# A change to a kernel

A Trainium2 kernel in raw Bass. Each change is traced through the code before it is run; then its result is given, and at the end why.

## The inputs

From the reference program:

~~~python
D_MODEL = 1024
BATCH = 1
SEQ = 2048
DEPTH = 1
CTX_LEN = 256
GRID_W = 64
D_INNER = 2 * D_MODEL
W_POOL = D_INNER // 2
W_SSD = D_INNER - W_POOL
POOL_WINDOWS = (2, 4, 8, 16)
N_POOL_GROUPS = len(POOL_WINDOWS)
POOL_GROUP_W = W_POOL // N_POOL_GROUPS
SSD_HEADDIM = 64
SSD_HEADS = W_SSD // SSD_HEADDIM
SSD_GROUPS = 4
SSD_HEADS_PER_GROUP = SSD_HEADS // SSD_GROUPS
D_STATE = 128
D_CONV = 4
CONV_LEFT = D_CONV // 2
CHUNK = 128
N_DIR = 2
GN = SSD_GROUPS * D_STATE
CONV_DIM = W_SSD + 2 * GN
OFF_POOL_Z = W_POOL
OFF_SSD_Z = 2 * W_POOL
OFF_XBC = 2 * W_POOL + W_SSD
OFF_DT = OFF_XBC + CONV_DIM
PROJ_DIM = OFF_DT + N_DIR * SSD_HEADS
EPS = 1e-6
_first_inputs = first_inputs
_narrow_inputs = first_inputs
CHUNK_2 = 64
D_MIX = D_MODEL
D_LRU = D_MIX // 2
D_ATTN = D_MIX - D_LRU
HEAD_DIM = 64
N_ATTN_HEADS = D_ATTN // HEAD_DIM
LRU_BLOCKS = 8
LRU_BLOCK_W = D_LRU // LRU_BLOCKS
CONV_W = 4
LRU_C = 8.0
Q_BLOCK = 128
N_IN = 2 * D_LRU + 4 * D_ATTN + N_ATTN_HEADS
def setup_inputs(seed=0):
    out = dict(first_inputs(seed))
    for name, value in second_inputs(seed + 1).items():
        if name != "x":
            out[name + "_2"] = value
    return out
def setup_inputs(seed=0):
    import zlib
    import numpy as np
    out = dict(_drawn_inputs(seed))
    spreads = {}
    factors = {'conv_b': 8.0, 'd_skip': 8.0, 'ssd_norm_w': 2.71, 'b_gate_a_2': 3.339}
    for name, (base, spread) in spreads.items():
        noise = np.random.default_rng([zlib.crc32(name.encode()), seed]).standard_normal(out[name].shape)
        drawn = base * np.exp(spread * noise) if base else spread * noise
        out[name] = __import__('jax').numpy.asarray(drawn.astype(out[name].dtype))
    for name, factor in factors.items():
        out[name] = (out[name] * factor).astype(out[name].dtype)
    return out
~~~

## The kernel

This version passes the check below. Parts that the changes do not touch are left out, as marked.

~~~python
from contextlib import ExitStack, contextmanager
import numpy as np
import concourse.bass as bass
from concourse import mybir
ALU = mybir.AluOpType
ACT = mybir.ActivationFunctionType
AX_X = mybir.AxisListType.X
F32 = mybir.dt.float32
F32R = mybir.dt.float32r
P = 128
D = 1024
KT = D // P
SEQ, CTX = 2048, 256
TOK = SEQ + CTX
LT, CT = SEQ // P, CTX // P
TT = LT + CT
CH = 512
NCH = SEQ // CH
EPS = 1e-6
W_HALF = 1024
HEADS, GROUPS, HPG, HD, NS = 16, 4, 4, 64, 128
NDH = 2 * HEADS
WINDOWS = (2, 4, 8, 16)
GRID_R, GRID_C = 32, 64
# ... lines 25 to 35 left out
        self.sem, self.base, self.local = sem, 0, 0
# ... lines 37 to 45 left out
        before = self.base + self.local
# ... lines 47 to 52 left out
class Kit:
    def __init__(self, nc):
        self.nc, self.in_use = nc, []
    def sbuf(self, ctx, name, shape, dt=F32):
        return ctx.enter_context(self.nc.sbuf_tensor(name, shape, dt))
    def psum(self, ctx, name, shape):
        return ctx.enter_context(self.nc.psum_tensor(name, shape, F32))
    def sem(self, name):
        self.in_use.append(self.nc.alloc_semaphore(name))
        return self.in_use[-1]
# ... lines 63 to 72 left out
        sb = lambda *args: kit.sbuf(ctx, *args)
# ... lines 74 to 322 left out
        self.turned, self.stored, self.func, self.scale, self.width = turned, stored, func, scale, width
# ... lines 324 to 327 left out
    def num(self, back=0):
        b = self.b0 - back
        return b if self.i is None else b + 2 * self.i
    def at(self, table, d=0):
        first = table[self.b0 + d]
        if self.i is None:
            return first
        rate = table[self.b0 + d + 2] - first
        for k in range(self.turns):
            assert table[self.b0 + d + 2 * k] == first + rate * k, (self.b0, d, k)
        return first + rate * self.i
RAW_W = 2 + SEQ + 3 + CTX + 1
CTX_AT = SEQ + 3
def project(nc, kit, a, s, name, kinds, plan, xT, w_dram, conv, has_ctx):
# ... lines 342 to 359 left out
    with ExitStack() as ctx:
        sb = lambda *args: kit.sbuf(ctx, *args)
# ... lines 362 to 389 left out
        def walk(eng, body, per=None):
# ... lines 391 to 403 left out
        with nc.Block() as block:
# ... lines 405 to 434 left out
                def body(w):
                    load_w(w, 2)
                    if kind_of[w.b0].how == "pool" and (w.b0 - kind_of[w.b0].first) % 2 == 0:
                        wait(sp, pool_ok, w.at(T_pool))
                        grp = (w.num() - kind_of[w.b0].first)
                        g0 = (w.b0 - kind_of[w.b0].first) // 2
                        g = g0 if w.i is None else g0 + w.i
                        if g0 == 0:
                            wait(sp, tok_out, 16 * T_tok[w.b0])
                        sp.dma_start(inv, a["inv_count"][g:g + 1, :].partition_broadcast(P) if isinstance(g, int)
                                     else a["inv_count"][bass.ds(g, 1), :].partition_broadcast(P)).then_inc(inv_in, 16)
                    if w.b0 >= 1:
                        stores(Where(w.b0 - 1, w.i, w.turns))
# ... lines 448 to 456 left out
            def _(act):
# ... lines 458 to 470 left out
                def body(w):
# ... lines 472 to 475 left out
                    for c in range(kd.chunks):
                        act.wait_ge(ch_ok, w.at(T_ch) + c + 1)
                        cols, width = chunk_cols(c)
# ... lines 479 to 495 left out
                        if kd.how == "conv":
                            at = conv.left + c * CH if c < NCH else conv.left + CTX_AT
# ... lines 498 to 500 left out
                        else:
                            at = c * CH if c < NCH else CTX_AT
                            act.activation(direct[n][:, at:at + width], src, kd.func,
                                           scale=kd.scale).then_inc(ev_ok, 1)
# ... lines 505 to 511 left out
            def _(v):
# ... lines 513 to 528 left out
                def step(ins):
                    dve.mark(ins)
                    v.wait_ge(dve.sem, dve.value)
                def conv_block(w):
# ... lines 533 to 535 left out
                    bias = conv.tab[:, bass.ds(conv.b_at + m, 1)] if w.i is not None \
# ... lines 537 to 547 left out
                def pool_block(w):
# ... lines 549 to 567 left out
                    rows = spans(box, u, GRID_R, lambda x, i, j: x[:, i:j, :])
# ... lines 569 to 573 left out
                def body(w):
                    kd = kind_of[w.b0]
                    low(w, 1)
                    if w.b0 >= 1:
                        read_groups(Where(w.b0 - 1, w.i, w.turns))
                    if kd.how == "conv":
                        conv_block(w)
                    if kd.how == "pool":
                        pool_block(w)
# ... lines 583 to 600 left out
            def _(pe):
                def turn(w, groups):
                    kd, n = kind_of[w.b0], w.b0 % 2
                    src = act_b if kd.how == "conv" else direct[n]
                    for g in groups:
                        if g == groups[0]:
                            if kd.how == "conv":
                                pe.wait_ge(silu_ok, w.at(T_conv, 1))
                            else:
                                pe.wait_ge(ev_ok, w.at(T_ch, 1))
                        wait(pe, te_ok, w.at(T_gr) + max(0, g - 2))
# ... lines 612 to 614 left out
                def body(w):
# ... lines 616 to 618 left out
                    for c in range(kd.chunks):
                        cols, width = chunk_cols(c)
                        if before is not None:
                            pe.wait_ge(ev_ok, w.at(T_ch, -1) + min(c, before.chunks - 1) + 1)
# ... lines 623 to 656 left out
def softplus(v, step, exp, out, x, t):
# ... lines 658 to 666 left out
    step(v.scalar_tensor_tensor(t[2], t[2], 1.0, t[0], ALU.add, ALU.mult))
    step(v.tensor_scalar(t[0], x, 0.0, None, ALU.max))
    step(v.scalar_tensor_tensor(out, t[2], 2.0, t[0], ALU.mult, ALU.add))
def ssd_decays(nc, kit, a, s, r):
    F = TT * NDH
    with ExitStack() as ctx:
        sb = lambda *args: kit.sbuf(ctx, *args)
        bias, alog = sb("dt_bias_row", [P, NDH]), sb("a_log_row", [P, NDH])
        xr, adt, tot = sb("dt_raw", [P, TT, NDH]), sb("adt", [P, TT, NDH]), sb("acum_end", [P, TT, NDH])
# ... lines 676 to 681 stand in the diff
        psE = kit.psum(ctx, "psE", [P, 2, 512])
        k = kit
# ... lines 684 to 690 stand in the diff
            def _(sp):
                for dst, src in ((bias[:], a["dt_bias"].partition_broadcast(P)), (alog[:], a["a_log"].partition_broadcast(P)),
                                 (xr[:], a["dt_tok"].rearrange("(t p) c -> p t c", p=P)),
                                 (sel[0][:], a["sel_last"]), (sel[1][:], a["sel_first"]),
# ... lines 695 to 705 stand in the diff
                act.activation(alog[:], alog[:], ACT.Exp).then_inc(e_done, 1)
                act.wait_ge(ek_ok, 1)
                act.activation(t[0][:], t[0][:], ACT.Exp).then_inc(e_done, 1)
                act.wait_ge(ac_ok, 4)
                act.activation(r.eac[:], r.acum[:], ACT.Exp).then_inc(e_done, 1)
                act.wait_ge(ek_ok, 2)
                act.activation(r.wst[:], t[0][:], ACT.Exp).then_inc(e_done, 1)
                act.activation(r.cdec[:], tot[:], ACT.Exp).then_inc(e_done, 1)
            @block.vector
            def _(v):
                def step(ins):
                    dve.mark(ins)
                    v.wait_ge(dve.sem, dve.value)
# ... lines 719 to 721 left out
                v.wait_ge(ld, 128)
# ... lines 723 to 735 left out
                v.tensor_tensor_scan(sums[:, 0, :], keepm[0][:], rows[:, 0, :], 0.0, ALU.mult, ALU.add).then_inc(scan_ok, 1)
                v.tensor_tensor_scan(sums[:, 1, ::-1], keepm[1][:, ::-1], rows[:, 1, ::-1], 0.0, ALU.mult,
                                     ALU.add).then_inc(scan_ok, 1)
                for d in range(2):
                    v.wait_ge(back_ok, d + 1)
                    v.tensor_copy(r.acum[:, :, d * HEADS:(d + 1) * HEADS],
                                  psB[:, d, 0:TT * HEADS].rearrange("p (t h) -> p t h", h=HEADS)).then_inc(ac_ok, 1)
                for d in range(2):
# ... lines 744 to 749 stand in the diff
                v.wait_ge(e_done, 4)
                v.tensor_tensor(r.wst[:], r.wst[:], r.dt[:], ALU.mult)
            @block.tensor
            def _(pe):
                pe.wait_ge(adt_ok, 1)
                for d in range(2):
                    for g in range(5):
                        q = 5 * d + g
# ... lines 758 to 762 left out
                for d in range(2):
                    pe.wait_ge(scan_ok, d + 1)
# ... lines 765 to 768 left out
                for d in range(2):
                    pe.wait_ge(ac_ok, d + 1)
                    pe.matmul(psE[:, d, 0:TT * HEADS].rearrange("p (t h) -> p t h", h=HEADS), sel[d][:],
                              r.acum[:, :, d * HEADS:(d + 1) * HEADS], start=True, stop=True).then_inc(end_ok, 1)
def heads_of(row):
    return row.unsqueeze(2).to_broadcast([P, HEADS, HD])
def by_head(t):
    return t.rearrange("p (h d) -> p h d", d=HD)
def ssd_states(nc, kit, a, s, r):
    STEPS = 19
    with ExitStack() as ctx:
        sb = lambda *args: kit.sbuf(ctx, *args)
        xs = [sb(f"st_xs{n}", [P, W_HALF]) for n in range(2)]
        bt = [sb(f"st_b{n}", [P, GROUPS * NS]) for n in range(2)]
        xw = [sb(f"st_xw{n}", [P, W_HALF]) for n in range(2)]
        mid = sb("st_mid", [P, W_HALF])
        psS = [kit.psum(ctx, f"psS{n}", [P, W_HALF]) for n in range(2)]
        k = kit
        ld = [k.sem(f"st_loaded{n}") for n in range(2)]
        zero_ok, xw_ok, s_ok, h_ok = (k.sem(f"st_{n}") for n in ("zeroed", "weighted", "summed", "state_ready"))
# ... lines 789 to 797 left out
        def walk(eng, body, count=0, tally=None):
# ... lines 799 to 810 left out
        with nc.Block() as block:
            @block.sync
            def _(sp):
                def load(j, n):
                    c = chunk(j)
                    if not isinstance(j, int) or j >= 2:
                        sp.wait_ge(s_ok, j - 1)
                    sp.dma_start(xs[n][:], tok(a["xs_tok"], c)).then_inc(ld[n], 16)
                    sp.dma_start(bt[n][:], tok(a["b_tok"], c)).then_inc(ld[n], 16)
# ... lines 820 to 827 left out
            def _(g):
                def body(j, half, n):
                    d = 0 if isinstance(j, int) and j >= 17 else 1
                    c = chunk(j)
                    weight = heads_of(one(r.wst, c)[:, d * HEADS:(d + 1) * HEADS])
                    g.wait_ge(ld[n], 32 * (half + 1))
                    if not isinstance(j, int) or j >= 2:
                        g.wait_ge(s_ok, j - 1)
                    g.tensor_tensor(by_head(xw[n][:]), by_head(xs[n][:]), weight, ALU.mult).then_inc(xw_ok, 1)
                walk(g, body)
            @block.tensor
            def _(pe):
                def body(j, half, n):
                    pe.wait_ge(xw_ok, j + 1)
                    if not isinstance(j, int) or j >= 2:
                        pe.wait_ge(h_ok, j - 1)
                    for grp in range(GROUPS):
                        mm = pe.matmul(psS[n][:, grp * 256:(grp + 1) * 256], bt[n][:, grp * NS:(grp + 1) * NS],
                                       xw[n][:, grp * 256:(grp + 1) * 256], start=True, stop=True)
                    mm.then_inc(s_ok, 1)
                walk(pe, body)
            @block.vector
            def _(v):
                v.memset(r.hb[:, 17, :], 0.0).then_inc(zero_ok, 1)
                v.memset(r.hf[0][:], 0.0).then_inc(zero_ok, 1)
                v.wait_ge(zero_ok, 2)
                def body(j, half, n):
                    c = chunk(j)
                    if isinstance(j, int) and j >= 17:
                        src, dst, d = r.hf[j - 17][:], r.hf[18 - j][:], 0
                    else:
                        src, dst, d = r.hb[:, c, :], r.hb[:, c - 1, :], 1
                    decay = heads_of(one(r.cdec, c)[:, d * HEADS:(d + 1) * HEADS])
                    v.wait_ge(s_ok, j + 1)
                    dve.mark(v.tensor_tensor(by_head(mid[:]), by_head(src), decay, ALU.mult))
                    v.wait_ge(dve.sem, dve.value)
                    v.tensor_tensor(dst, mid[:], psS[n][:], ALU.add).then_inc(h_ok, 1)
                    v.wait_ge(h_ok, j + 1)
                walk(v, body, 1, dve)
def ssd_outputs(nc, kit, a, s, r):
# ... lines 868 to 892 stand in the diff
            return t[c * P:(c + 1) * P, :] if isinstance(c, int) else t[bass.ds(c * P, P), :]
        def cols(t, c):
            t = t.rearrange("g n l -> n g l")
            return t[:, :, c * P:(c + 1) * P] if isinstance(c, int) else t[:, :, bass.ds(c * P, P)]
        def part(t, c, d):
            return t[:, c, d * HEADS:(d + 1) * HEADS]
# ... lines 899 to 1013 stand in the diff
                    pe.wait_ge(S["xw_ok"], c + 1)
                    if not first:
# ... lines 1016 to 1029 stand in the diff
                        pe.wait_ge(S["g_ok"], c)
                    offset(n, r.hf[n]).then_inc(S["off_f_ok"], 1)
                    pe.wait_ge(S["m_ok"], 2 * c + 2)
                    pe.wait_ge(S["xd_ok"], 3 * c + 3)
                    for q in range(2):
# ... lines 1035 to 1048 stand in the diff
                    early(2 * i + 2, i + 1, 0)
# ... lines 1050 to 1056 stand in the diff
        r = Names()
        r.dt, r.acum, r.eac, r.wst, r.cdec = (sb("ssd_" + n, [P, TT, NDH]) for n in ("dt", "acum", "eac", "wst", "cdec"))
        r.dskip = sb("ssd_dskip", [P, HEADS])
        ssd_decays(nc, kit, a, s, r)
        r.hb = sb("ssd_hb", [P, LT + 2, W_HALF])
        r.hf = [sb(f"ssd_hf{n}", [P, W_HALF]) for n in range(2)]
        ssd_states(nc, kit, a, s, r)
        ssd_outputs(nc, kit, a, s, r)
def walk_tiles(eng, body, tally=None, per=0):
# ... lines 1066 to 1084 left out
def mix_out(nc, kit, a, s):
    MT = 2 * KT
    with ExitStack() as ctx:
        sb = lambda *args: kit.sbuf(ctx, *args)
# ... lines 1089 to 1106 left out
        S = k.sems("m_", ("rows_in", "scaled", "w_hi_ok", "w_lo_ok", "ssq", "root4", "gs", "yp", "hi_p", "hi_g", "lo_p", "lo_g",
                  "pool", "turn_g", "turn_h", "half", "r", "sq", "root", "x1", "mv", "root2", "hn", "ev_a", "ev_v",
                  "d_in", "zp_in", "g_in", "x_in", "x1_out", "h2_out", "sum_ok"))
        p_in = [k.sem(f"m_piece_loaded{n}") for n in range(4)]
        dve = Tally(k.sem("m_dve_chain"))
        with nc.Block() as block:
            @block.sync
            def _(sp):
# ... lines 1115 to 1122 left out
                def load(t):
# ... lines 1124 to 1131 left out
                    sp.dma_start(g[:], rows_at(a["g_tok"], t)).then_inc(S["g_in"], 16)
# ... lines 1133 to 1135 left out
                def body(t, n):
                    if not ends(t) and not (isinstance(t, int) and t == LT - 2):
                        load(t + 2)
                    sp.wait_ge(S["x1"], t + 1)
                    if not ends(t):
                        sp.dma_start(xt[:], rows_at(a["x"], t + 1)).then_inc(S["x_in"], 16)
                    sp.dma_start(rows_at(a["x1"], t), rt[:]).then_inc(S["x1_out"], 16)
# ... lines 1143 to 1158 left out
            def _(act):
                for q in range(MT):
                    v_at = V_PSCALE + q if q < KT else V_SNORM + q - KT
                    act.wait_ge(S["scaled"], q + 1)
                    act.activation(w_hi[:, q, :], piece[q % 4][:], ACT.Copy,
                                   scale=s.cols1[:, v_at:v_at + 1]).then_inc(S["w_hi_ok"], 1)
                def squares(t):
# ... lines 1166 to 1173 left out
                    act.activation(st4[:, 1, :], st4[:, 0, :], ACT.Sqrt, scale=1.0 / 256,
                                   bias=s.eps[:, 0:1]).then_inc(S["root4"], 1)
# ... lines 1176 to 1182 left out
                def evacuate(t):
# ... lines 1184 to 1186 left out
                    for q in range(KT // 2):
                        ins = act.activation(tiles(h2t)[:, q, :], psH[:, q, :], ACT.Identity,
                                             scale=s.mod2[:, 1, q:q + 1], bias=s.mod2[:, 0, q:q + 1])
                    ins.then_inc(S["ev_a"], 1)
                def body(t, n):
                    if not ends(t):
                        squares(t + 1)
                        highs(t + 1, 1 - n)
                    if not starts(t):
                        evacuate(t - 1)
                    act.wait_ge(S["r"], 2 * (t + 1))
                    for q in range(2):
                        ins = act.activation(hn[:, q * CH:(q + 1) * CH], rt[:, q * CH:(q + 1) * CH], ACT.Square,
                                             accum_out=st1[:, q:q + 1])
                        ins.then_inc(S["sq"], 1)
                    act.wait_ge(S["sum_ok"], t + 1)
                    act.activation(st1[:, 3:4], st1[:, 2:3], ACT.Sqrt, scale=1.0 / D, bias=s.eps[:, 0:1]).then_inc(S["root"], 1)
                    act.wait_ge(S["mv"], t + 1)
                    act.activation(st1[:, 5:6], mv[:, 1:2], ACT.Sqrt, bias=s.eps[:, 1:2]).then_inc(S["root2"], 1)
# ... lines 1206 to 1211 left out
                def step(ins):
                    dve.mark(ins)
                    v.wait_ge(dve.sem, dve.value)
# ... lines 1215 to 1289 left out
            def _(pe):
                def front(t, n):
# ... lines 1292 to 1323 left out
                def body(t, n):
                    half(t, n, 0)
                    if not ends(t):
                        front(t + 1, 1 - n)
                    if not starts(t):
                        turned_norm(t - 1)
                    half(t, n, 1)
# ... lines 1331 to 1335 left out
def split_h2(nc, kit, a, hT):
    hi, lo = hT
    with ExitStack() as ctx:
        h = [kit.sbuf(ctx, f"h2_raw{n}", [P, SEQ]) for n in range(2)]
        ld = [kit.sem(f"h2_loaded{n}") for n in range(2)]
# ... lines 1341 to 1373 left out
def lru(nc, kit, a, s):
    NT = W2 // P
    with ExitStack() as ctx:
        sb = lambda *args: kit.sbuf(ctx, *args)
        xc, rr, ii, rt, zr = (sb(f"l_{n}", [P, NT, SEQ]) for n in ("xc", "gate_a", "gate_x", "root", "zr"))
        inv = [sb(f"l_inv{n}", [P, SEQ]) for n in range(2)]
        dec = [sb(f"l_decay{n}", [P, SEQ]) for n in range(2)]
# ... lines 1381 to 1383 left out
        ones = sb("l_ones", [P, 2])
# ... lines 1385 to 1388 left out
        S = k.sems("l_", ("w_zero", "w_in", "gate", "sig", "ask", "exp", "halfc", "tanh", "root", "ix", "u", "h",
                          "sq", "hz", "out", "sum", "rms"))
        x_in, z_in = [k.sem(f"l_x_loaded{n}") for n in range(NT)], k.sem("l_z_loaded")
# ... lines 1392 to 1455 left out
                def step(ins):
                    dve.mark(ins)
                    v.wait_ge(dve.sem, dve.value)
# ... lines 1459 to 1483 left out
        sb = lambda *args: kit.sbuf(ctx, *args)
# ... lines 1485 to 1487 left out
        rows, one, sums = sb("f_rows", [NH2, SEQ]), sb("f_ones", [NH2, SEQ]), sb("f_sums", [NH2, SEQ])
        whole = sb("f_scaled", [NH2, SEQ])
        parts = [sb(f"f_part{n}", [NH2, SEQ], F32R) for n in range(2)]
        S = kit.sems("f_", ("fl_in", "ask", "exp", "soft", "soft_out", "rows_in", "sums", "out"))
# ... lines 1492 to 1511 left out
                def step(ins):
                    dve.mark(ins)
                    v.wait_ge(dve.sem, dve.value)
# ... lines 1515 to 1525 left out
                v.tensor_copy(parts[0][:], whole[:]).then_inc(S["sums"], 1)
                v.wait_ge(S["sums"], 1)
                v.tensor_tensor(parts[1][:], whole[:], parts[0][:].bitcast(F32), ALU.subtract).then_inc(S["sums"], 1)
def attention(nc, kit, a, s, y):
    VD, QT = HD2 + 1, SEQ // P
# ... lines 1531 to 1539 left out
    with ExitStack() as ctx:
        sb = lambda *args: kit.sbuf(ctx, *args)
        rk, rq = sb("t_k_raw", [P, SEQ]), sb("t_q_raw", [P, SEQ])
        KA, QA = ([sb(f"t_{m}{n}", [P, SEQ], F32R) for n in range(2)] for m in ("KA", "QA"))
        KB, QB = ([sb(f"t_{m}{n}", [KB_ROWS, SEQ], F32R) for n in range(2)] for m in ("KB", "QB"))
# ... lines 1545 to 1548 left out
        causal, full = sb("t_causal", [P, 2, P]), sb("t_full", [P, P])
        ident_r, mask_q, mask_k = sb("t_ident", [P, P], F32R), sb("t_mask_q", [P, P], F32R), sb("t_mask_k", [P, 2 * P], F32R)
# ... lines 1551 to 1553 left out
        psS = [kit.psum(ctx, f"t_psS{n}", [P, 2, CH]) for n in range(2)]
        psO = kit.psum(ctx, "t_psO", [VD, CH])
        psX = kit.psum(ctx, "t_psX", [P, CH])
        turned_y = psX[:, 0:4 * VD].rearrange("p (t d) -> p t d", d=VD)
        S = kit.sems("t_", ("tables_in", "ready", "raw_in", "act_split", "dve_split", "first", "first_read", "max",
                            "x_turned", "x_read", "logits", "prob", "pv", "out_read", "spare"))
        row_in = [kit.sem(f"t_rows_loaded{n}") for n in range(2)]
# ... lines 1561 to 1569 left out
        with nc.Block() as block:
# ... lines 1571 to 1589 left out
                def rows(h, n):
                    g.dma_start(KM[n][HD2:HD2 + 2, :], a["forget"][h]).then_inc(row_in[n], 16)
                    g.dma_start(KB[n][HD2:HD2 + 2, :], a["forget"][h]).then_inc(row_in[n], 16)
                    g.dma_start(va[n][:, :, 0:HD2], heads_v[h]).then_inc(row_in[n], 16)
# ... lines 1594 to 1716 left out
            def _(v):
                def step(ins):
                    dve.mark(ins)
                    v.wait_ge(dve.sem, dve.value)
                def split(h, n, k):
                    cols = slice(k % 2 * (SEQ // 2), (k % 2 + 1) * (SEQ // 2))
# ... lines 1723 to 1787 left out
                v.tensor_copy(mask_k[:, 0:P], full[:]).then_inc(S["ready"], 1)
# ... lines 1789 to 1800 left out
def out2(nc, kit, a, s, y):
    NT = W2 // P
    with ExitStack() as ctx:
        sb = lambda *args: kit.sbuf(ctx, *args)
        w_hi, w_lo = sb("o_w_hi", [P, 2 * NT, D], F32R), sb("o_w_lo", [P, 2 * NT, D], F32R)
        gate, gain, bias = (sb(f"o_{n}", [P, D]) for n in ("gate", "gain", "bias"))
# ... lines 1807 to 1816 left out
        bn, mv, st = sb("o_bn", [P, 2, 6]), sb("o_mv", [P, 2]), sb("o_st", [P, 2])
        psA, psR = (kit.psum(ctx, f"o_ps{n}", [P, 2, CH]) for n in "AR")
        psG = [kit.psum(ctx, f"o_psG{n}", [P, NT, P]) for n in range(2)]
        S = kit.sems("o_", ("rows_in", "scaled", "w_hi", "w_lo", "za_in", "za", "sq", "root", "ya", "turn", "hi_r",
                            "hi_a", "lo_r", "lo_a", "prod", "res", "mv", "root2", "norm", "y"))
# ... lines 1822 to 1824 left out
        half = LT // 2
        def walk(eng, body, tally=None, per=0):
# ... lines 1827 to 1838 left out
        def late(t):
            return not isinstance(t, int) or t >= 2
        with nc.Block() as block:
# ... lines 1842 to 1855 left out
                def body(t, i, n):
                    sp.wait_ge(S["y"], t + 1)
                    sp.dma_start(rows_at(a["out"], t), x[n][:]).then_inc(out[n], 16)
                    if not isinstance(t, int) or t < LT - 2:
                        sp.wait_ge(out[n], 16 * (i + 1))
                        load(t + 2, n)
# ... lines 1862 to 1867 left out
                def body(t, i, n):
                    g.wait_ge(S["norm"], t + 1)
                    g.tensor_tensor(x[n][:], x[n][:], bias[:], ALU.add).then_inc(S["y"], 1)
# ... lines 1871 to 1873 left out
            def _(act):
                for q in range(2 * NT):
                    v_at = V2_NLRU + q
                    act.wait_ge(S["scaled"], q + 1)
                    act.activation(w_hi[:, q, :], piece[q % 2][:], ACT.Copy,
                                   scale=s.cols2[:, v_at:v_at + 1]).then_inc(S["w_hi"], 1)
# ... lines 1880 to 1894 left out
                def body(t, i, n):
                    if not ends(t):
                        highs(t + 1, i + n, 1 - n)
                    act.wait_ge(S["mv"], t + 1)
                    act.activation(st[:, 0:1], mv[:, 1:2], ACT.Sqrt, bias=s.eps[:, 1:2]).then_inc(S["root2"], 1)
# ... lines 1900 to 1903 left out
                def step(ins):
                    dve.mark(ins)
                    v.wait_ge(dve.sem, dve.value)
# ... lines 1907 to 1968 left out
                def body(t, i, n):
                    if not ends(t):
                        turn(t + 1, 1 - n)
                    pe.wait_ge(S["lo_r"], t + 1)
                    pe.wait_ge(S["lo_a"], t + 1)
                    if not starts(t):
                        pe.wait_ge(S["res"], t)
                    for m, acc in enumerate((psR, psA)):
                        for h in range(2):
                            for q in range(m * NT, (m + 1) * NT):
                                for j, (yy, w) in enumerate(((yh, w_hi), (yh, w_lo), (yl, w_hi))):
                                    mm = pe.matmul(acc[:, h, :], yy[n][:, q, :], w[:, q, h * CH:(h + 1) * CH],
                                                   start=(q == m * NT and j == 0), stop=(q == (m + 1) * NT - 1 and j == 2))
                        mm.then_inc(S["prod"], 1)
# ... lines 1983 to 1985 left out
def packed(inputs):
    i = {k: np.asarray(v) for k, v in inputs.items()}
    tiles = lambda v: np.ascontiguousarray(v.reshape(-1, P).T)
    def rows(w):
        return w.reshape(-1, P, w.shape[1]).transpose(1, 0, 2)
# ... lines 1991 to 2010 left out
    upper = (r[:, None] <= r[None, :]).astype(f)
    return {
        "x": i["x"][0], "ctx": i["ctx"][0], "cols1": cols1, "cols2": cols2, "ident": np.eye(P, dtype=f),
        "c3": np.ascontiguousarray(c3.reshape(KT, P, 3).transpose(1, 0, 2)),
        "wada": blocks(wada, 256), "gate_bias": np.concatenate([i["b_ada"][0, 2 * D:], i["b_ada_2"][0, 2 * D:]]).reshape(8, 256),
        "w_in": blocks(w_in, P), "w_in_2": blocks(w_in_2, P), "inv_count": inv,
        "sel_last": np.outer(r == P - 1, np.ones(P)).astype(f), "sel_first": np.outer(r == 0, np.ones(P)).astype(f),
        "keep_fwd": np.tile((np.arange(TOK) % P != 0).astype(f), (HEADS, 1)),
# ... lines 2019 to 2024 stand in the diff
        "pool_w": np.ascontiguousarray(i["pool_w"][0].reshape(4, 2, P, 256).transpose(2, 0, 1, 3)),
        "w_out": np.ascontiguousarray(rows(i["w_out"][0])), "final_norm": i["final_norm_w"].reshape(1, D),
        "b_fgate": np.repeat(i["b_fgate_2"][0], P // NH2).reshape(P, 1),
        "w_gate_a": i["w_gate_a_2"][0], "w_gate_x": i["w_gate_x_2"][0],
        "w_out_2": np.ascontiguousarray(rows(i["w_out_2"][0])),
        "ln_gain": i["ln_gain_2"][0].reshape(1, D), "ln_bias": i["ln_bias_2"][0].reshape(1, D),
    }
# ... lines 2032 to 2038 stand in the diff
def tables(nc, kit, a, s):
    ok = kit.sem("tables_loaded")
    with nc.Block() as block:
        @block.sync
        def _(sp):
            for dst, src in ((s.cols1, a["cols1"]), (s.cols2, a["cols2"]), (s.ident, a["ident"])):
                sp.dma_start(dst[:], src).then_inc(ok, 16)
            sp.wait_ge(ok, 48)
# ... lines 2047 to 2051 left out
    kit, s = Kit(nc), Names()
    with ExitStack() as keep:
        s.cols1, s.cols2 = kit.sbuf(keep, "cols1", [P, P]), kit.sbuf(keep, "cols2", [P, 64])
        s.ident = kit.sbuf(keep, "ident", [P, P])
# ... lines 2056 to 2087 left out
~~~

## The check

Each version is built for the chip and then run in the instruction-level simulator with its race detector on. The run must end, and the outputs must be finite and agree with the reference within bounds. A version can fail by a data race, a semaphore race, a deadlock, NaN or inf, wrong values, a read of memory that it has not written, or a refusal by the build. The simulator fills memory that was never written with NaN and refuses most reads of bytes that still belong to an earlier tile.

## Change 1, to the kernel above

~~~diff
--- before.py
+++ after.py
@@ -676,6 +676,7 @@
         t = [sb(f"sp_tmp{n}", [P, TT, NDH]) for n in range(3)]
         sel = [sb(f"sel_{n}", [P, P]) for n in ("last", "first")]
         rows, sums = sb("adt_rows", [HEADS, 2, TOK]), sb("acum_rows_sb", [HEADS, 2, TOK])
+        parts = [sb(f"acum_part{n}", [HEADS, 2, TOK], F32R) for n in range(2)]
         keepm = [sb(f"chunk_keep{n}", [HEADS, TOK]) for n in range(2)]
         psA = [kit.psum(ctx, f"psA{n}", [HEADS, 4, P]) for n in range(2)]
         psB = kit.psum(ctx, "psB", [P, 2, 512])
@@ -684,7 +685,7 @@
         ld, ek_ok, e_done = k.sem("d_loaded"), k.sem("d_exp_asked"), k.sem("d_exp_done")
         adt_ok, tr_ok, rd_ok = k.sem("d_adt_ready"), k.sem("d_rows_turned"), k.sem("d_rows_read")
         scan_ok, back_ok, ac_ok, end_ok = (k.sem(n) for n in ("d_scanned", "d_sums_turned", "d_acum_ready", "d_ends_ready"))
-        st = k.sem("d_rows_stored")
+        st, part_ok = k.sem("d_rows_stored"), k.sem("d_part_ready")
         dve = Tally(k.sem("d_dve_chain"))
         with nc.Block() as block:
             @block.sync
@@ -695,11 +696,12 @@
                                  (keepm[0][:], a["keep_fwd"]), (keepm[1][:], a["keep_bwd"]),
                                  (r.dskip[:], a["d_skip"].partition_broadcast(P))):
                     sp.dma_start(dst, src).then_inc(ld, 16)
-                sp.wait_ge(scan_ok, 2)
-                for d in range(2):
-                    sp.dma_start(a["acum_rows"][:, d * HEADS:(d + 1) * HEADS, :].rearrange("t h l -> h t l"),
-                                 sums[:, d].rearrange("h (t l) -> h t l", l=P)).then_inc(st, 16)
-                sp.wait_ge(st, 32)
+                for m in range(2):
+                    sp.wait_ge(part_ok, m + 1)
+                    for d in range(2):
+                        sp.dma_start(a["acum_rows"][m, :, d * HEADS:(d + 1) * HEADS, :].rearrange("t h l -> h t l"),
+                                     parts[m][:, d].rearrange("h (t l) -> h t l", l=P).bitcast(F32)).then_inc(st, 16)
+                sp.wait_ge(st, 64)
             @block.scalar
             def _(act):
                 act.wait_ge(ld, 128)
@@ -744,6 +746,10 @@
                     v.wait_ge(end_ok, d + 1)
                     v.tensor_copy(tot[:, :, d * HEADS:(d + 1) * HEADS],
                                   psE[:, d, 0:TT * HEADS].rearrange("p (t h) -> p t h", h=HEADS)).then_inc(ac_ok, 1)
+                v.wait_ge(scan_ok, 2)
+                v.tensor_copy(parts[0][:], sums[:]).then_inc(part_ok, 1)
+                v.wait_ge(part_ok, 1)
+                v.tensor_tensor(parts[1][:], sums[:], parts[0][:].bitcast(F32), ALU.subtract).then_inc(part_ok, 1)
                 v.wait_ge(ac_ok, 4)
                 step(v.tensor_tensor(t[0][:], tot[:], r.acum[:], ALU.subtract))
                 v.nop().then_inc(ek_ok, 1)
@@ -868,25 +874,27 @@
     with ExitStack() as ctx:
         sb = lambda *args: kit.sbuf(ctx, *args)
         two = lambda name, shape: [sb(f"{name}{n}", shape) for n in range(2)]
-        rowb, xs, bt, zt = two("y_decay", [P, NDH, P]), two("y_xs", [P, W_HALF]), two("y_b", [P, 512]), two("y_z", [P, W_HALF])
+        dec, xs, bt, zt = two("y_decay", [P, NDH, P]), two("y_xs", [P, W_HALF]), two("y_b", [P, 512]), sb("y_z", [P, W_HALF])
+        seg_r, seg_l = sb("y_seg_r", [10, NDH * P], F32R), sb("y_seg_l", [10, 8, P], F32R)
         bT, cT = two("y_bT", [P, GROUPS, P]), two("y_cT", [P, GROUPS, P])
         xd = two("y_xd", [P, 2, W_HALF])
-        xw, xk = two("y_xw", [P, W_HALF]), sb("y_xskip", [P, W_HALF])
-        cbm = two("y_cb", [P, 2, GROUPS, P])
-        y, t2 = two("y_out", [P, W_HALF]), sb("y_t2", [P, W_HALF])
-        mid = sb("y_mid", [P, W_HALF])
-        tri = sb("y_masks", [P, 2, P])
+        xw, xk = sb("y_xw", [P, W_HALF]), sb("y_xskip", [P, W_HALF])
+        cb = two("y_cb", [P, GROUPS, P])
+        y, tmp = sb("y_out", [P, W_HALF]), sb("y_tmp", [P, W_HALF])
+        tri, tri_r = sb("y_masks", [P, 2, P]), sb("y_masks_r", [P, 2, P], F32R)
+        ident_r = sb("y_ident", [P, P], F32R)
         psCB = kit.psum(ctx, "psCB", [P, GROUPS, P])
+        psE = kit.psum(ctx, "psSeg", [P, 4, P])
         psS = kit.psum(ctx, "psSt", [P, W_HALF])
         psY = kit.psum(ctx, "psY", [P, W_HALF])
         psO = kit.psum(ctx, "psO", [P, W_HALF])
         k = kit
-        names = ("xw_ok", "xd_ok", "cb_ok", "cbm_ok", "s_ok", "h_ok", "segf_ok", "expf_ok", "expb_ok", "m_ok",
-                 "off_f_ok", "off_b_ok", "t1_ok", "t2_ok", "yd_ok", "g_ok", "relu_ok")
+        names = ("xw_ok", "xd_ok", "cb_ok", "cbm_ok", "s_ok", "h_ok", "seg_ok", "exp_ok", "m_ok", "ready",
+                 "off_f_ok", "off_b_ok", "t1_ok", "t2_ok", "yd_ok", "g_ok")
         S = k.sems("y_", names)
         ld = [k.sem(f"y_loaded{n}") for n in range(2)]
-        st = [k.sem(f"y_stored{n}") for n in range(2)]
-        mk_in = k.sem("y_masks_loaded")
+        st, z_in = k.sem("y_stored"), k.sem("y_z_loaded")
+        mk_in, const_in, row_in = k.sem("y_masks_loaded"), k.sem("y_seg_constants_loaded"), k.sem("y_seg_rows_loaded")
         dve = Tally(k.sem("y_dve_chain"))
         NC = LT
         def tokens(t, c):
@@ -899,115 +907,134 @@
         with nc.Block() as block:
             @block.sync
             def _(sp):
-                sp.dma_start(tri[:, 0], a["upper"]).then_inc(mk_in, 16)
-                sp.dma_start(tri[:, 1], a["lower"]).then_inc(mk_in, 16)
+                sp.dma_start(tri[:, 0], a["causal_turned"]).then_inc(mk_in, 16)
+                sp.dma_start(tri[:, 1], a["causal"]).then_inc(mk_in, 16)
                 def load(c, n):
-                    row = a["acum_rows"][c:c + 1] if isinstance(c, int) else a["acum_rows"][bass.ds(c, 1)]
-                    sp.dma_start(rowb[n][:].rearrange("p h l -> p (h l)"),
-                                 row.rearrange("o h l -> o (h l)").partition_broadcast(P)).then_inc(ld[n], 16)
                     for dst, src in ((xs[n][:], tokens(a["xs_tok"], c)), (bt[n][:], tokens(a["b_tok"], c)),
-                                     (zt[n][:], tokens(a["z_tok"], c)), (bT[n][:], cols(a["bT"], c)), (cT[n][:], cols(a["cT"], c))):
+                                     (bT[n][:], cols(a["bT"], c)), (cT[n][:], cols(a["cT"], c))):
                         sp.dma_start(dst, src).then_inc(ld[n], 16)
-                def store(c, n):
+                def store(c, n, last=False):
                     sp.wait_ge(S["g_ok"], c + 1)
-                    sp.dma_start(tokens(a["g_tok"], c), y[n][:]).then_inc(st[n], 16)
+                    sp.dma_start(tokens(a["g_tok"], c), y[:]).then_inc(st, 16)
+                    if not last:
+                        sp.dma_start(zt[:], tokens(a["z_tok"], c + 1)).then_inc(z_in, 16)
                 load(0, 0)
+                sp.dma_start(zt[:], tokens(a["z_tok"], 0)).then_inc(z_in, 16)
                 load(1, 1)
                 with sp.Fori(0, NC // 2 - 1) as i:
                     for n in range(2):
                         store(2 * i + n, n)
                         load(2 * i + n + 2, n)
                 for n in range(2):
-                    store(NC - 2 + n, n)
-                for n in range(2):
-                    sp.wait_ge(st[n], 16 * NC // 2)
+                    store(NC - 2 + n, n, n == 1)
+                sp.wait_ge(st, 16 * NC)
             @block.gpsimd
             def _(g):
-                with g.Fori(0, NC // 2) as i:
+                def rows(c):
+                    at = (lambda m: a["acum_rows"][m, c]) if isinstance(c, int) else \
+                        (lambda m: a["acum_rows"][m, bass.ds(c, 1)].rearrange("o h l -> (o h) l"))
+                    for m in range(2):
+                        g.dma_start(seg_r[m:m + 1, :].rearrange("o (h l) -> o h l", l=P),
+                                    at(m).rearrange("(o h) l -> o h l", o=1)).then_inc(row_in, 16)
+                        g.dma_start(seg_l[2 + 4 * m:6 + 4 * m], at(m).rearrange("(q j) l -> j q l", j=4)).then_inc(row_in, 16)
+                def body(c, half, n, last):
+                    g.wait_ge(ld[n], 64 * (half + 1))
+                    if not isinstance(c, int) or c > 0:
+                        g.wait_ge(S["s_ok"], c)
+                    g.tensor_tensor(by_head(xw[:]), by_head(xs[n][:]), heads_of(part(r.wst, c, 0)),
+                                    ALU.mult).then_inc(S["xw_ok"], 1)
+                    for d in range(2):
+                        g.tensor_tensor(by_head(xd[n][:, d, :]), by_head(xs[n][:]), heads_of(part(r.dt, c, d)),
+                                        ALU.mult).then_inc(S["xd_ok"], 1)
+                    if not isinstance(c, int) or c > 0:
+                        g.wait_ge(S["t1_ok"], c)
+                    g.tensor_tensor(by_head(xk[:]), by_head(xs[n][:]), heads_of(r.dskip[:]),
+                                    ALU.mult).then_inc(S["xd_ok"], 1)
+                    if isinstance(c, int) and c == 0:
+                        g.wait_ge(S["seg_ok"], 8)
+                    if not last:
+                        rows(c + 1)
+                g.dma_start(seg_r[:], a["seg_r"]).then_inc(const_in, 16)
+                g.dma_start(seg_l[:], a["seg_l"]).then_inc(const_in, 16)
+                g.wait_ge(const_in, 32)
+                rows(0)
+                for n in range(2):
+                    body(n, 0, n, False)
+                with g.Fori(1, NC // 2 - 1) as i:
                     for n in range(2):
-                        c = 2 * i + n
-                        g.wait_ge(ld[n], 96 * (i + 1))
-                        g.tensor_tensor(by_head(xw[n][:]), by_head(xs[n][:]), heads_of(part(r.wst, c, 0)),
-                                        ALU.mult).then_inc(S["xw_ok"], 1)
-                        for d in range(2):
-                            g.tensor_tensor(by_head(xd[n][:, d, :]), by_head(xs[n][:]), heads_of(part(r.dt, c, d)),
-                                            ALU.mult).then_inc(S["xd_ok"], 1)
-                        g.wait_ge(S["t1_ok"], c)
-                        g.tensor_tensor(by_head(xk[:]), by_head(xs[n][:]), heads_of(r.dskip[:]),
-                                        ALU.mult).then_inc(S["xd_ok"], 1)
+                        body(2 * i + n, i, n, False)
+                for n in range(2):
+                    body(NC - 2 + n, NC // 2 - 1, n, n == 1)
             @block.scalar
             def _(act):
-                with act.Fori(0, NC // 2) as i:
+                def body(c, half, n):
+                    for q in range(8):
+                        act.wait_ge(S["seg_ok"], 8 * c + q + 1)
+                        if q == 0 and (not isinstance(c, int) or c > 1):
+                            act.wait_ge(S["yd_ok"], c - 1)
+                        act.activation(dec[n][:, 4 * q:4 * q + 4, :], psE[:], ACT.Exp).then_inc(S["exp_ok"], 1)
+                for n in range(2):
+                    body(n, 0, n)
+                with act.Fori(1, NC // 2) as i:
                     for n in range(2):
-                        c = 2 * i + n
-                        act.wait_ge(ld[n], 96 * (i + 1))
-                        for h in range(HEADS, NDH):
-                            ins = act.activation(rowb[n][:, h, :], rowb[n][:, h, :], ACT.Relu, scale=-1.0,
-                                                 bias=r.acum[:, c, h:h + 1])
-                        ins.then_inc(S["relu_ok"], 1)
-                        act.wait_ge(S["relu_ok"], c + 1)
-                        act.activation(rowb[n][:, HEADS:NDH, :], rowb[n][:, HEADS:NDH, :], ACT.Exp,
-                                       scale=-1.0).then_inc(S["expb_ok"], 1)
-                        act.wait_ge(S["segf_ok"], c + 1)
-                        act.activation(rowb[n][:, 0:HEADS, :], rowb[n][:, 0:HEADS, :], ACT.Exp).then_inc(S["expf_ok"], 1)
+                        body(2 * i + n, i, n)
             @block.vector
             def _(v):
                 def step(ins):
                     dve.mark(ins)
                     v.wait_ge(dve.sem, dve.value)
                 def front(c, half, n):
-                    v.wait_ge(ld[n], 96 * (half + 1))
-                    for h in range(HEADS):
-                        ins = v.tensor_scalar(rowb[n][:, h, :], rowb[n][:, h, :], r.acum[:, c, h:h + 1], 0.0,
-                                              ALU.subtract, ALU.min)
-                    ins.then_inc(S["segf_ok"], 1)
                     v.wait_ge(S["cb_ok"], c + 1)
-                    for d in range(2):
-                        ins = v.tensor_tensor(cbm[n][:, d], psCB[:], tri[:, d].unsqueeze(1).to_broadcast([P, GROUPS, P]),
-                                              ALU.mult)
-                        ins.then_inc(S["cbm_ok"], 1)
+                    v.tensor_copy(cb[n][:], psCB[:]).then_inc(S["cbm_ok"], 1)
                     if not isinstance(c, int) or c > 0:
                         v.wait_ge(S["h_ok"], c)
-                    step(v.tensor_tensor(by_head(mid[:]), by_head(r.hf[n][:]), heads_of(part(r.cdec, c, 0)), ALU.mult))
+                    step(v.tensor_tensor(by_head(tmp[:]), by_head(r.hf[n][:]), heads_of(part(r.cdec, c, 0)), ALU.mult))
                     v.wait_ge(S["s_ok"], c + 1)
                     if not isinstance(c, int) or c > 0:
                         v.wait_ge(S["off_f_ok"], c)
-                    v.tensor_tensor(r.hf[1 - n][:], mid[:], psS[:], ALU.add).then_inc(S["h_ok"], 1)
-                    for d, e in enumerate((S["expf_ok"], S["expb_ok"])):
-                        v.wait_ge(e, c + 1)
-                        v.wait_ge(S["cbm_ok"], 2 * c + d + 1)
-                        m = rowb[n][:, d * HEADS:(d + 1) * HEADS, :].rearrange("p (g q) l -> p g q l", g=GROUPS)
-                        v.tensor_tensor(m, m, cbm[n][:, d].unsqueeze(2).to_broadcast([P, GROUPS, HPG, P]),
+                    v.tensor_tensor(r.hf[1 - n][:], tmp[:], psS[:], ALU.add).then_inc(S["h_ok"], 1)
+                def products(c, n):
+                    v.wait_ge(S["cbm_ok"], c + 1)
+                    for d in range(2):
+                        v.wait_ge(S["exp_ok"], 8 * c + 4 * d + 4)
+                        m = dec[n][:, d * HEADS:(d + 1) * HEADS, :].rearrange("p (g q) l -> p g q l", g=GROUPS)
+                        v.tensor_tensor(m, m, cb[n][:].unsqueeze(2).to_broadcast([P, GROUPS, HPG, P]),
                                         ALU.mult).then_inc(S["m_ok"], 1)
                 def back(c, half, n):
                     v.wait_ge(S["off_f_ok"], c + 1)
-                    if not isinstance(half, int) or half > 0:
-                        v.wait_ge(st[n], 16 * half)
-                    step(v.tensor_tensor(by_head(y[n][:]), by_head(psO[:]), heads_of(part(r.eac, c, 0)), ALU.mult))
+                    if not isinstance(c, int) or c > 0:
+                        v.wait_ge(st, 16 * c)
+                    step(v.tensor_tensor(by_head(y[:]), by_head(psO[:]), heads_of(part(r.eac, c, 0)), ALU.mult))
                     v.wait_ge(S["yd_ok"], c + 1)
-                    v.tensor_tensor(y[n][:], y[n][:], psY[:], ALU.add).then_inc(S["t1_ok"], 1)
+                    v.tensor_tensor(y[:], y[:], psY[:], ALU.add).then_inc(S["t1_ok"], 1)
                     v.wait_ge(S["off_b_ok"], c + 1)
-                    step(v.tensor_tensor(by_head(t2[:]), by_head(psO[:]), heads_of(part(r.eac, c, 1)), ALU.mult))
-                    step(v.tensor_tensor(y[n][:], y[n][:], t2[:], ALU.add))
-                    v.tensor_tensor(y[n][:], y[n][:], zt[n][:], ALU.mult).then_inc(S["g_ok"], 1)
+                    v.wait_ge(S["h_ok"], c + 1)
+                    step(v.tensor_tensor(by_head(tmp[:]), by_head(psO[:]), heads_of(part(r.eac, c, 1)), ALU.mult))
+                    step(v.tensor_tensor(y[:], y[:], tmp[:], ALU.add))
+                    v.wait_ge(z_in, 16 * (c + 1))
+                    v.tensor_tensor(y[:], y[:], zt[:], ALU.mult).then_inc(S["g_ok"], 1)
                 v.wait_ge(mk_in, 32)
+                v.tensor_copy(tri_r[:], tri[:]).then_inc(S["ready"], 1)
+                v.tensor_copy(ident_r[:], s.ident[:]).then_inc(S["ready"], 1)
                 front(0, 0, 0)
+                products(0, 0)
                 front(1, 0, 1)
                 back(0, 0, 0)
+                products(1, 1)
                 with v.Fori(1, NC // 2) as i:
                     with dve.turn(i - 1, 8, NC // 2 - 1):
-                        front(2 * i, i, 0)
-                        back(2 * i - 1, i - 1, 1)
-                        front(2 * i + 1, i, 1)
-                        back(2 * i, i, 0)
+                        for n in range(2):
+                            front(2 * i + n, i, n)
+                            back(2 * i + n - 1, i, 1 - n)
+                            products(2 * i + n, n)
                 back(NC - 1, NC // 2 - 1, 1)
             @block.tensor
             def _(pe):
                 def early(c, half, n):
-                    pe.wait_ge(ld[n], 96 * (half + 1))
+                    pe.wait_ge(ld[n], 64 * (half + 1))
                     first = isinstance(c, int) and c == 0
                     if not first:
-                        pe.wait_ge(S["cbm_ok"], 2 * c)
+                        pe.wait_ge(S["cbm_ok"], c)
                     for g in range(GROUPS):
                         mm = pe.matmul(psCB[:, g, :], bT[n][:, g, :], cT[n][:, g, :], start=True, stop=True)
                     mm.then_inc(S["cb_ok"], 1)
@@ -1016,14 +1043,23 @@
                         pe.wait_ge(S["h_ok"], c)
                     for g in range(GROUPS):
                         mm = pe.matmul(psS[:, g * 256:(g + 1) * 256], bt[n][:, g * NS:(g + 1) * NS],
-                                       xw[n][:, g * 256:(g + 1) * 256], start=True, stop=True)
+                                       xw[:, g * 256:(g + 1) * 256], start=True, stop=True)
                     mm.then_inc(S["s_ok"], 1)
                 def offset(c, state):
                     for g in range(GROUPS):
                         mm = pe.matmul(psO[:, g * 256:(g + 1) * 256], cT[c][:, g, :], state[:, g * 256:(g + 1) * 256],
                                        start=True, stop=True)
                     return mm
-                def late(c, n):
+                def exponents(c, q):
+                    if q == 0:
+                        pe.wait_ge(row_in, 64 * (c + 1))
+                    if not isinstance(c, int) or c > 0 or q > 0:
+                        pe.wait_ge(S["exp_ok"], 8 * c + q)
+                    out = psE[:].rearrange("p h l -> p (h l)")
+                    pe.matmul(out, seg_l[:, q, :], seg_r[:, q * CH:(q + 1) * CH], start=True, stop=False)
+                    pe.matmul(psE[:], ident_r[:], tri_r[:, q // 4].unsqueeze(1).to_broadcast([P, 4, P]), start=False,
+                              stop=True).then_inc(S["seg_ok"], 1)
+                def late(c, n, last=False):
                     first = isinstance(c, int) and c == 0
                     if not first:
                         pe.wait_ge(S["h_ok"], c)
@@ -1035,14 +1071,19 @@
                         pe.matmul(psY[:, q * CH:(q + 1) * CH], s.ident[:], xk[:, q * CH:(q + 1) * CH],
                                   start=True, stop=False, skip_group_check=True)
                         for h in range(8 * q, 8 * q + 8):
+                            if not last and h % 2 == 0:
+                                exponents(c + 1, h // 2)
                             for d in range(2):
-                                mm = pe.matmul(psY[:, h * HD:(h + 1) * HD], rowb[n][:, d * HEADS + h, :],
+                                mm = pe.matmul(psY[:, h * HD:(h + 1) * HD], dec[n][:, d * HEADS + h, :],
                                                xd[n][:, d, h * HD:(h + 1) * HD], start=False,
                                                stop=(h == 8 * q + 7 and d == 1), skip_group_check=True)
                     mm.then_inc(S["yd_ok"], 1)
                     pe.wait_ge(S["t1_ok"], c + 1)
                     offset(n, r.hb[:, c, :]).then_inc(S["off_b_ok"], 1)
+                pe.wait_ge(S["ready"], 2)
                 early(0, 0, 0)
+                for q in range(8):
+                    exponents(0, q)
                 with pe.Fori(0, NC // 2 - 1) as i:
                     early(2 * i + 1, i, 1)
                     late(2 * i, 0)
@@ -1050,7 +1091,7 @@
                     late(2 * i + 1, 1)
                 early(NC - 1, NC // 2 - 1, 1)
                 late(NC - 2, 0)
-                late(NC - 1, 1)
+                late(NC - 1, 1, True)
 def ssd(nc, kit, a, s):
     with ExitStack() as ctx:
         sb = lambda *args: kit.sbuf(ctx, *args)
@@ -2019,6 +2060,9 @@
         "keep_bwd": np.tile((np.arange(TOK) % P != P - 1).astype(f), (HEADS, 1)),
         "upper": upper, "lower": np.ascontiguousarray(upper.T),
         "causal": ((upper.T - 1) * 1e30).astype(f),
+        "seg_r": np.concatenate([np.zeros((2, NDH * P)),
+                                 np.tile(-1.0 * (np.arange(NDH * P) // P % 4 == np.arange(4)[:, None]), (2, 1))]).astype(f),
+        "seg_l": np.ones((10, 8, P), f),
         "causal_turned": np.ascontiguousarray(((upper - 1) * 1e30).astype(f)),
         "dt_bias": i["dt_bias"][0].reshape(1, NDH), "a_log": i["a_log"][0].reshape(1, NDH),
         "d_skip": i["d_skip"][0].reshape(1, HEADS),
@@ -2032,7 +2076,7 @@
 SCRATCH = {"gate_rows": [P, 2 * D],
            "xs_tok": [TOK, W_HALF], "b_tok": [TOK, GROUPS * NS], "z_tok": [SEQ, W_HALF], "dt_tok": [TOK, NDH],
            "bT": [4, P, SEQ], "cT": [4, P, SEQ], "zpT": [8, P, SEQ], "dT": [8, P, SEQ],
-           "acum_rows": [TT, NDH, P], "g_tok": [SEQ, W_HALF],
+           "acum_rows": [2, TT, NDH, P], "g_tok": [SEQ, W_HALF],
            "x1": [SEQ, D], "h2T": [KT, P, SEQ],
            "xcT": [4, P, SEQ], "zrT": [4, P, SEQ], "qkT": [8, P, SEQ], "va_tok": [SEQ, 2 * W2], "flT": [1, NH2, SEQ],
            "softf": [P, P], "forget": [NH2, 2, SEQ], "hzT": [4, P, SEQ]}
~~~

### Trace

1. The hunks, in order.
 - `ssd_decays` buffers: adds `parts`, two F32R [16,2,2304] tiles, and the semaphore `part_ok`.
 - `ssd_decays` sync: stores `parts[0]`, then `parts[1]`, to `acum_rows[m]`. The final wait is `st` 64.
 - `ssd_decays` vector: adds a hi/lo split of `sums`.
 - `ssd_outputs` buffers: `rowb` becomes `dec`. Adds `seg_r`, `seg_l`, `tri_r`, `ident_r` and PSUM `psE`. Single `zt`, `xw`, `y`, `tmp`; `cb` replaces `cbm`.
 - Sync: masks become the additive ones; four loads per chunk; separate `z_in`, single `st`.
 - GpSimd: `rows(c)` DMAs, loops peeled. Scalar: only Exp from `psE`. Vector: `front`/`products`/`back`. Tensor: `exponents`, interleaved in `late`.
 - Inputs `seg_r`, `seg_l`; `acum_rows` gains a leading 2.

2. Split in `ssd_decays`. `v.wait_ge(scan_ok, 2)` precedes the copy into `parts[0]`, and `part_ok` 1 is waited for before the subtraction reads it. SP issues two stores after `part_ok` 1 and two after 2, so 4 × 16 = 64. The source is bitcast to F32 and the destination is F32, so this HWDGE DMA does not cast. Each view is [16,18,128] on both sides. The tiles add 2 × 18432 bytes while `r.hb` is not yet allocated; the printed tiles sum to about 119 KB.

3. Is the new exponent right? `seg_r` rows 0 and 1 hold acum hi and lo as (h l); rows 2 to 9 hold -1 where `h % 4 == j`, twice. `seg_l` rows 0 and 1 are ones; row 2+4m+j holds acum_m of head 4q+j. For q=5, columns 2560 to 3071 are heads 20 to 23, and `(q j) l -> j q l` gives row j head 20+j. The product is acum[h,l] - acum[h,s], the same sign as the old forward subtract and as the old backward exp(-relu(acum[s]-acum[l])). Mask 0 is `causal_turned` (0 for s<=l), mask 1 is `causal` (0 for s>=l), where the multiplicative `upper` and `lower` were 1. `q // 4` picks direction 0 for heads 0 to 15. Masked entries are near -1e30 and Exp takes them to 0, so the product with finite `cb` is 0. Hi plus lo keeps the fp32 accuracy, and 1, -1 and the identity are exact.

4. Operand legality. K is 10 for `seg_l` and `seg_r`, output [128,512], one bank. The second matmul is all F32R with a zero-step moving operand and `start=False` directly behind the first, with nothing else writing that bank. `psY` groups are open meanwhile but in other banks, so the `first_mm` clear misses them. The F32 to F32R DMAs are issued by `g`; the Trainium skill's DMA page allows a cast only from GpSimd. Banks: psCB 1, psE 1, psS 2, psY 2, psO 2, exactly 8.

5. SBUF in `ssd_outputs`, per partition.
 - Outer: five tables 11520, dskip 64, hb 73728, hf 8192, total 93504.
 - Inner: dec 32768, xs 8192, bt 4096, zt 4096, seg_r 16384, seg_l 4096, bT and cT 8192, xd 16384, xw 4096, xk 4096, cb 4096, y 4096, tmp 4096, tri 1024, tri_r 1024, ident_r 512, total 117248.
 - Kept: cols1 512, cols2 256, ident 512, total 1280.
 Together 212032. The Trainium skill's SBUF page gives about 208 KiB, leaving about 800 bytes. The old inner sum was 115712, so growth is 1536. Lines 2056 to 2087 may keep more tiles and are left out; `eps` and `mod2` [P,2,8] take about 72 bytes. The printed sum fits, narrowly.

6. Can `rows(c+1)` overwrite `seg_r` while PE reads it? For c=0, `g.wait_ge(S["seg_ok"], 8)` puts it after exponents(0,7). For c=5, `t1_ok` 5 was waited for; t1 of chunk 4 follows `yd_ok` 5, whose matmul comes after exponents(5,7) inside `late(4)`. Matmuls complete in order. Last: body(14) issues rows(15), body(15) none. `row_in` gets 64 per chunk, and PE waits 64(c+1) before the next batch can be issued, so increments do not mix. The constants are waited for with `const_in` 32 before rows(0).

7. `psE` and `dec`. exponents(c,q) waits for `exp_ok` 8c+q, meaning every earlier tile was read. ACT waits for `seg_ok` 8c+q+1. ACT overwriting `dec[n]` for c=2 waits for `yd_ok` 1, the last `psY` matmul of late(0), which also waited for the in-place products. `products` waits for `exp_ok` 8c+4, then 8c+8, covering its own half.

8. `xw` single: `s_ok` c means early(c-1) finished reading. `xk`: `t1_ok` c. `xd[n]`: body(c-1) already waited for `t1_ok` c-1, so the `psY` matmuls of late(c-2) are over. `cb[n]` is rewritten two chunks later on DVE, behind several completed `step`s. `psCB` is reused after `cbm_ok` c, now one increment per chunk.

9. `tmp` is shared. front(c+1) reads it in the add to `hf`, then back(c) writes it, yet back(c) waits only for `h_ok` c+1, while that add brings `h_ok` to c+2. Is the overwrite unordered? The first `step` in back(c), on `y`, is issued after the add on the strict-FIFO VectorE, and its completion is waited for by `dve.sem`. PE's `off_b_ok` then follows `t1_ok`, a still later instruction. So the add has finished reading. The next front writes `tmp` only after the `step` that read it.

10. `y` and `zt`. back(c) waits for `st` 16c, so store c-1 has landed. SP issues store c and the load of z for c+1 after `g_ok` c+1, the reader of both. The last store skips z. `z_in` reaches 16(c+1) only for chunk c, and `st` ends at 256. load(c+2) follows `g_ok` c+1, after late(c) and g's body(c).

11. Deadlock, a middle trip. PE: early(5), late(4), early(6), late(5). late(4) needs rows(5), issued by g after `t1_ok` 4, and exp of chunk 5, gated by `yd_ok` 4; both come from chunk 3. `m_ok` 10 comes from products(4), placed after back(3) and before front(5). front(5) needs `off_f_ok` 5, given early in late(4). back(4) needs `yd_ok` 5, and late(4) asks nothing of products(5). The start closes too: exponents(0) need g, ACT and VectorE's `ready` 2, body(0) waits for `seg_ok` 8, and early(1) waits for `cbm_ok` 1 and `xw_ok` 2. At the end, late(14) makes exponents(15) and late(15) makes none.

12. Counts. DVE steps per trip: two fronts with 1 and two backs with 3 make 8, matching `dve.turn(i - 1, 8, ...)`. `ld[n]` is 64 per load, with half 0, i, 7 in g and PE. `ready` reaches 2 before PE uses `tri_r` and `ident_r`.

13. Weighing. No ordering, count or value fault was found. The riskiest new access is the rewrite of `seg_r`/`seg_l`, closed by `g.wait_ge(S["t1_ok"], c)` and `g.wait_ge(S["seg_ok"], 8)`. The residual doubt is the narrow SBUF margin with the kept tiles partly unprinted. The forecast is a pass.

Verdict before the run: it passes the check (chance of passing: 77 in 100).

### Result

The version passed the check.

## Why change 1 passed

A near version deadlocked:

~~~text
DeadlockException: Deadlock detected!
simulate(): machine quiescent with 58 timeline(s) still parked — deadlock:
  core 0 I-15915: parked on SemWait { wait: SyncWait { sync_type: semaphore, id: 135, ant_name: Some("y_g_ok"), wait_mode: sem_ge_reg, wait_value: None, wait_reg: Some("SP_tmp_6497") }, receive_overhead_ns: 0 }
  core 0 I-6571: parked on SemWait { wait: SyncWait { sync_type: semaphore, id: 136, ant_name: Some("y_loaded0"), wait_mode: sem_ge_imm, wait_value: Some(80), wait_reg: None }, receive_overhead_ns: 35 }
[cut]
~~~

From that version to this one:

~~~diff
--- before.py
+++ after.py
@@ -939,5 +939,5 @@
                         g.dma_start(seg_l[2 + 4 * m:6 + 4 * m], at(m).rearrange("(q j) l -> j q l", j=4)).then_inc(row_in, 16)
                 def body(c, half, n, last):
-                    g.wait_ge(ld[n], 80 * (half + 1))
+                    g.wait_ge(ld[n], 64 * (half + 1))
                     if not isinstance(c, int) or c > 0:
                         g.wait_ge(S["s_ok"], c)
@@ -1032,5 +1032,5 @@
             def _(pe):
                 def early(c, half, n):
-                    pe.wait_ge(ld[n], 80 * (half + 1))
+                    pe.wait_ge(ld[n], 64 * (half + 1))
                     first = isinstance(c, int) and c == 0
                     if not first:
~~~

The easiest place to break is the `ld[n]` threshold. `load(c, n)` used to make six transfers, 96 per load. This change takes out the `rowb` transfer and moves `zt` to its own semaphore `z_in`. Four remain, `xs`, `bt`, `bT` and `cT`, each with `.then_inc(ld[n], 16)`, so one load is worth 64. Both readers match it: `g.wait_ge(ld[n], 64 * (half + 1))` and `pe.wait_ge(ld[n], 64 * (half + 1))`. The `half` passed is always c // 2, so each wait asks for exactly the loads of its own chunk and earlier ones in that slot.

The near version asked for `80 * (half + 1)`. After `load(0, 0)` the semaphore stands at 64. The next increments to `ld[0]` come from `load(2, 0)`, which SP issues after `store(0, 0)`, and that waits for `g_ok` 1. `g_ok` 1 needs `back(0)`, hence the products and states of chunk 0, hence the very engines held at 80. The message shows both ends: I-6571 on `y_loaded0` with `Some(80)`, and I-15915 on `y_g_ok` with a register value, likely SP's wait in the looped `store`. The message does not name the engine of I-6571.

The rule, that a wait must be reachable by increments issued without it, comes from the code; the stop comes from the message.

On a chip. No chip run of this version is shown, and a pass in the simulator leaves that open.

The trace in hindsight. The forecast was right. Step 12 decides it with "`ld[n]` is 64 per load", helped by step 1's "four loads per chunk", but it gives the point one clause, and step 13 ranks the `seg_r`/`seg_l` rewrite as riskiest instead. Step 12's "with half 0, i, 7 in g and PE" is false for PE: its loop passes `i` for chunk 2i + 1 but `i + 1` for chunk 2i + 2, still c // 2. The sums recount: 117248 inner, 212032 in all, about 800 bytes below the limit of about 208 KiB. Step 5's figure for `eps` and `mod2` rested on left-out lines; the pass settles that the whole fits. It also settles in the simulator the shared `tmp` of step 9 and the operand legality of step 4.

To carry over. When transfers are dropped from a load or moved to another semaphore, recount the increments per load and compare every engine's threshold with it, especially where the next load waits on the result of this one.
